# A change to a kernel

A Trainium2 kernel in Tile. Each change is traced through the code before it is run; then its result is given, and at the end why.

## The inputs

From the reference program:

~~~python
D_MODEL = 1024
BATCH = 1
SEQ = 256
DEPTH = 2
DEC_BATCH = 1
DEC_SEQ = 256
PAST_LEN = 128
GRID_W = 64
N_EVEN = (DEPTH + 1) // 2
N_ODD = DEPTH // 2
NA_HEADS = 8
NA_HEAD_DIM = 64
NA_WIDTH = NA_HEADS * NA_HEAD_DIM
NA_WIN_R = 8
NA_WIN_C = 16
SGU_WIDTH = 512
SGU_GROUPS = 4
SGU_GROUP_DIM = SGU_WIDTH // SGU_GROUPS
SGU_CHUNK = 128
MLA_HEADS = 8
MLA_Q_LORA = 256
MLA_KV_LORA = 128
MLA_NOPE = 64
MLA_ROPE = 32
MLA_V = 64
MLA_WIDTH = MLA_HEADS * MLA_V
MLA_Q_BLOCK = 128
ROPE_THETA = 10000.0
CONV_WIDTH = 512
CONV_K = 31
D_FF = 2816
FFN_CONV_K = 3
LN_EPS = 1e-5
RMS_EPS = 1e-6
ALPHA = (2 * DEPTH) ** 0.25
BETA = (8 * DEPTH) ** -0.25
EVEN_IN = 3 * NA_WIDTH + 2 * SGU_WIDTH
EVEN_MIX = NA_WIDTH + SGU_WIDTH
ODD_IN = MLA_Q_LORA + MLA_KV_LORA + MLA_ROPE + 2 * CONV_WIDTH
ODD_MIX = MLA_WIDTH + CONV_WIDTH
kernel_name = 'hybrid_natten_sgu_mla_conformer_encoder'
~~~

The reference program's inputs, by name, type and shape:

~~~text
x_prompt: float32 [1, 256, 1024]
x_sample: float32 [1, 256, 1024]
w_in_even: float32 [1, 1024, 2560]
rpb: float32 [1, 8, 15, 31]
sgu_ln_g: float32 [1, 512]
sgu_ln_b: float32 [1, 512]
sgu_w: float32 [1, 4, 128, 128]
sgu_b: float32 [1, 4, 128]
w_out_even: float32 [1, 1024, 1024]
w_in_odd: float32 [1, 1024, 1440]
q_norm_g: float32 [1, 256]
w_uq: float32 [1, 256, 768]
kv_norm_g: float32 [1, 128]
w_ukv: float32 [1, 128, 1024]
conv_w: float32 [1, 31, 512]
conv_b: float32 [1, 512]
conv_ln_g: float32 [1, 512]
conv_ln_b: float32 [1, 512]
w_out_odd: float32 [1, 1024, 1024]
ffn_w_up: float32 [2, 1024, 5632]
ffn_conv_w: float32 [2, 3, 5632]
ffn_conv_b: float32 [2, 5632]
ffn_w_down: float32 [2, 2816, 1024]
ln1_g: float32 [2, 1024]
ln1_b: float32 [2, 1024]
ln2_g: float32 [2, 1024]
ln2_b: float32 [2, 1024]
~~~

## The kernel

This version passes the check below. Parts that the changes do not touch are left out, as marked.

~~~python
from contextlib import ExitStack
import concourse.bass as bass
import concourse.tile as tile
from concourse import mybir
from concourse.masks import make_identity
# ... lines 6 to 11 stand in the diff
P = 128
D = 1024
KC = 8
S = 256
T = 512
NT = 4
ALPHA = 4.0 ** 0.25
# ... lines 19 to 24 stand in the diff
                  ("fw0", 44 * 4), ("fw1", 44 * 4), ("qg", 2), ("kvg", 1),
                  ("cw", 4 * 32), ("clg", 4), ("clb", 4)):
    PCOL[_name] = (_n, _w)
    _n += _w
NPAR = _n
class Ctx:
    pass
def bcast_rows(ap, offset, n):
    return bass.AP(ap.tensor, offset, [[0, P], [1, n]])
@with_exitstack
def tile_encoder(ctx: ExitStack, tc: tile.TileContext, I, O):
    nc = tc.nc
    const = ctx.enter_context(tc.tile_pool(name="const", bufs=1))
    rawp = ctx.enter_context(tc.tile_pool(name="rawp", bufs=4))
    wp = ctx.enter_context(tc.tile_pool(name="wp", bufs=12))
    actp = ctx.enter_context(tc.tile_pool(name="actp", bufs=30))
# ... lines 41 to 47 stand in the diff
        return f"{s}_{cnt[0]}"
    def act(shape, dt=F32, s="a"):
        return actp.tile(shape, dt, tag="act", name=nm(s))
    def tmp(shape, dt=F32, s="t"):
# ... lines 52 to 61 stand in the diff
        hi = wp.tile([P, 1024], F32R, tag="w", name=nm("whi"))
        nc.scalar.copy(out=hi[:, :n], in_=raw[:, :n])
        lo = wp.tile([P, 1024], F32R, tag="w", name=nm("wlo"))
        nc.vector.tensor_tensor(out=lo[:, :n], in0=raw[:, :n], in1=hi[:, :n].bitcast(F32), op=ALU.subtract)
        return hi, lo
    def split(dst, src, sl=slice(0, 512)):
        nc.scalar.copy(out=dst[:, 0, sl], in_=src)
        nc.vector.tensor_tensor(out=dst[:, 1, sl], in0=src, in1=dst[:, 0, sl].bitcast(F32), op=ALU.subtract)
    ident = const.tile([P, P], F32, name="ident")
    make_identity(nc, ident)
    par = const.tile([P, NPAR], F32, name="par")
    nc.scalar.dma_start(out=par, in_=I["par"])
    epsc = const.tile([P, 3], F32, name="epsc")
    nc.vector.memset(epsc[:, 0:1], LN_EPS)
    nc.vector.memset(epsc[:, 1:2], RMS_EPS)
    nc.vector.memset(epsc[:, 2:3], -0.5)
    def pc(name, i):
        o, _ = PCOL[name]
        return par[:, o + i:o + i + 1]
    def gemm_feat(ps, hi, lo, xT, seqs=(0, 1), n=KC):
        if len(seqs) == 2:
            tsl = slice(0, T)
        else:
            tsl = slice(seqs[0] * S, seqs[0] * S + S)
        for k in range(n):
            xh, xl = xT[k][:, 0, tsl], xT[k][:, 1, tsl]
            wh, wl = hi[:, k * P:(k + 1) * P], lo[:, k * P:(k + 1) * P]
            mm(ps[:, tsl], wh, xh, k == 0, False)
            mm(ps[:, tsl], wh, xl, False, False)
            mm(ps[:, tsl], wl, xh, False, k == n - 1)
    def gemm_tok(pss, xk, t, hi, lo, slices, first, last):
        xh, xl = xk[:, 0, t * P:(t + 1) * P], xk[:, 1, t * P:(t + 1) * P]
        for ps, sl in zip(pss, slices):
            n = sl.stop - sl.start
            mm(ps[:, :n], xh, hi[:, sl], first, False)
            mm(ps[:, :n], xh, lo[:, sl], False, False)
        for ps, sl in zip(pss, slices):
            n = sl.stop - sl.start
            mm(ps[:, :n], xl, hi[:, sl], False, last)
    def rstd_of(var, eps):
        r = small(2, "rstd")
        nc.vector.tensor_scalar(out=r[:, 0:1], in0=var, scalar1=eps, scalar2=None, op0=ALU.add)
        nc.gpsimd.tensor_tensor(out=r[:, 1:2], in0=r[:, 0:1], in1=epsc[:, 2:3], op=ALU.pow)
        return r[:, 1:2]
    def stats(srcs):
        st = sp.tile([P, 2, 6], F32, tag="st", bufs=4, name=nm("st"))
        for i, s_ in enumerate(srcs):
            nc.vector.bn_stats(out=st[:, i, :], in_=s_)
        mv = small(2, "mv")
        nc.vector.bn_aggr(out=mv, in_=st[:, :len(srcs), :])
        return mv[:, 0:1], rstd_of(mv[:, 1:2], LN_EPS)
    def normalize(out, src, mu, rstd):
        nc.vector.tensor_scalar(out=out, in0=src, scalar1=mu, scalar2=rstd, op0=ALU.subtract, op1=ALU.mult)
    xscr = [nc.dram_tensor(f"xscr{i}", (NT, P, D), F32, kind="Internal").ap() for i in range(3)]
# ... lines 116 to 146 stand in the diff
        banks = {}
        for t in range(NT):
# ... lines 149 to 155 stand in the diff
            if q == 1:
                sl = slice(s * S, s * S + S)
                for k in range(KC):
                    if s == 0:
                        xT.append(act([P, 2, T], F32R, "xT"))
                    src = banks[k // 2][:, (k % 2) * S:(k % 2) * S + S]
# ... lines 162 to 214 stand in the diff
            x = act([P, 2, T], F32R, "xT")
            split(x, xr[:, :T])
            xT.append(x)
            hi, lo = wload(I["wug"][k], 1024)
            for c in range(4):
                sl = slice(c * P, (c + 1) * P)
                mm(psu[c], hi[:, sl], x[:, 0, :], k == 0, False)
                mm(psu[c], hi[:, sl], x[:, 1, :], False, False)
                mm(psu[c], lo[:, sl], x[:, 0, :], False, k == KC - 1)
            for t in range(NT):
                gemm_tok([psg[t]], x, t, hi, lo, [slice(512, 1024)], k == 0, k == KC - 1)
        sgr = act([P, 1024], s="sgr")
        nc.gpsimd.dma_start(out=sgr, in_=bcast_rows(I["sgu_rows"], 0, 1024))
        sgb = act([P, 1024], s="sgb")
        nc.gpsimd.dma_start(out=sgb[:, :512], in_=bcast_rows(I["sgu_rows"], 1024, 512))
        nc.gpsimd.dma_start(out=sgb[:, 512:], in_=I["sgu_wT"])
        uT, vt = [], []
        for i in range(2):
            uT.append(act([P, 2, 512], s="uT"))
            vt.append(act([P, 2, 512], s="vt"))
        for c in range(4):
            nc.scalar.activation(out=uT[c // 2][:, c % 2, :], in_=psu[c], func=AF.Gelu_apprx_tanh)
        for t in range(NT):
            v = vt[t // 2][:, t % 2, :]
            nc.scalar.activation(out=v, in_=psg[t], func=AF.Gelu_apprx_tanh)
            mu, rstd = stats([v])
# ... lines 241 to 246 stand in the diff
            for kk in range(2):
                k = 2 * k2 + kk
                for t in range(NT):
                    gemm_tok([psv[t]], xT[k], t, hi, lo, [slice(kk * 512, kk * 512 + 512)], k == 0, k == KC - 1)
# ... lines 251 to 269 stand in the diff
                hi, lo = wload(I["wqk"][:, 2 * p + j].rearrange("p k n -> p (k n)"), 1024)
# ... lines 271 to 357 stand in the diff
            for kk in range(2):
# ... lines 359 to 364 stand in the diff
            a = tmp([P, nh, 32], s="ra")
            b = tmp([P, nh, 32], s="rb")
            nc.vector.tensor_tensor(out=a, in0=src, in1=rope[:, q, 0:1, :].broadcast_to([P, nh, 32]), op=ALU.mult)
            nc.vector.tensor_tensor(out=b[:, :, 0:16], in0=src[:, :, 16:32],
                                    in1=rope[:, q, 1:2, 0:16].broadcast_to([P, nh, 16]), op=ALU.mult)
            nc.vector.tensor_tensor(out=b[:, :, 16:32], in0=src[:, :, 0:16],
# ... lines 371 to 378 stand in the diff
                ss = small(1, "ss")
                nc.scalar.activation(out=c[:, o:o + w], in_=psc[t][:, o:o + w], func=AF.Square, accum_out=ss)
                v = small(1, "v")
                nc.vector.tensor_scalar(out=v, in0=ss, scalar1=1.0 / w, scalar2=None, op0=ALU.mult)
                rstd = rstd_of(v, RMS_EPS)
                nc.vector.tensor_scalar(out=c[:, o:o + w], in0=psc[t][:, o:o + w], scalar1=rstd, scalar2=None,
                                        op0=ALU.mult)
            apply_rope(c[:, None, 384:416], psc[t][:, None, 384:416], t % 2, 1)
            for i in range(3):
                nc.tensor.transpose(ct_ps[i][:, t * P:(t + 1) * P], c[:, i * P:(i + 1) * P], ident)
            nc.tensor.transpose(ct_ps[3][0:32, t * P:(t + 1) * P], c[:, 384:416], ident)
        for i in range(3):
            xv = tmp([P, 512], s="cv")
# ... lines 392 to 468 stand in the diff
        last_up = None
        banks = {}
        order = [[(0, 1)], ] + [[(j,)] for j in range(2, NPAIR)]
        loaded = {}
        def conv(ps, ch):
            c = tmp([P, 2, S], s="cv")
            pv = ps.rearrange("p (s t) -> p s t", s=2)
            nc.scalar.activation(out=c, in_=pv, func=AF.Identity, scale=pc(fw, ch * 4 + 1), bias=pc(fw, ch * 4 + 3))
            nc.vector.scalar_tensor_tensor(out=c[:, :, 1:S], in0=pv[:, :, 0:S - 1], scalar=pc(fw, ch * 4),
                                           in1=c[:, :, 1:S], op0=ALU.mult, op1=ALU.add)
            nc.vector.scalar_tensor_tensor(out=c[:, :, 0:S - 1], in0=pv[:, :, 1:S], scalar=pc(fw, ch * 4 + 2),
                                           in1=c[:, :, 0:S - 1], op0=ALU.mult, op1=ALU.add)
            return c
        def evac(j, psg, psv):
            cg = conv(psg, 2 * j)
            cv = conv(psv, 2 * j + 1)
            nc.scalar.activation(out=cg, in_=cg, func=AF.Silu)
            nc.vector.tensor_tensor(out=cg, in0=cg, in1=cv, op=ALU.mult)
            g = act([P, 2, T], F32R, "gT")
            split(g, cg.rearrange("p s t -> p (s t)"))
            gT.append(g)
        def load(j):
            out = []
            for v in range(2):
                hi, lo = wload(wu[:, j, v].rearrange("p k n -> p (k n)"), 1024)
                out.append((bank(pA, "up"), hi, lo))
            return out
        head = [load(0), load(1)]
        for s in range(2):
            for hd in head:
                for ps, hi, lo in hd:
# ... lines 500 to 512 stand in the diff
                gemm_tok([psB[t]], gT[k], t, *w0[k], halves[1:], k == 0, False)
        psA = [bank(pA, "dn0") for _ in range(NT)]
        for k in range(2):
            for t in range(NT):
                gemm_tok([psA[t]], gT[k], t, *w0[k], halves[:1], k == 0, False)
        NL = 4
        after = None
        for k in range(2, NPAIR - NL):
            w = wload(wd[k], 1024)
# ... lines 522 to 528 stand in the diff
            for i in range(NL):
                gemm_tok([psA[t], psB[t]], gT[NPAIR - NL + i], t, *w[i], halves, False, i == NL - 1)
# ... lines 531 to 549 stand in the diff
        nc.vector.tensor_tensor(out=res.x[t], in0=res.x[t], in1=res.rows[1], op=ALU.add)
        nc.sync.dma_start(out=O["y"][t], in_=res.x[t])
def layout(inp):
    import numpy as np
    f = {k: np.asarray(v) for k, v in inp.items()}
    a = {}
    x = np.concatenate([f["x_prompt"][0], f["x_sample"][0]], axis=0)
    a["x"] = x.reshape(NT, P, D)
    a["xT"] = x.T.reshape(KC, P, T)
    wi = f["w_in_even"][0]
    a["wug"] = wi[:, 1536:2560].reshape(KC, P, 1024)
    a["wv"] = wi[:, 1024:1536].reshape(KC, P, 512).transpose(1, 0, 2)
    a["wqk"] = wi[:, :1024].reshape(KC, P, 2, 4, P).transpose(1, 3, 2, 0, 4).reshape(P, 8, KC, P)
    for i, n in enumerate(("w_out_even", "w_out_odd")):
        a[f"wout{i}"] = f[n][0].reshape(KC, P, 2, 512).transpose(1, 2, 0, 3)
    for l in range(2):
        a[f"wup{l}"] = f["ffn_w_up"][l].reshape(KC, P, 2, NPAIR, P).transpose(1, 3, 2, 0, 4)
        a[f"wdn{l}"] = f["ffn_w_down"][l].reshape(NPAIR, P, D)
    wo = f["w_in_odd"][0]
    a["wglu"] = wo[:, 416:].reshape(KC, P, 2, 4, P).transpose(1, 3, 2, 0, 4)
    a["wc"] = wo[:, :416].reshape(KC, P, 416).transpose(1, 0, 2)
    a["wuq"] = f["w_uq"][0].reshape(2, P, 768).transpose(1, 0, 2)
    a["wukv"] = f["w_ukv"][0].reshape(P, 8, 2, 64).transpose(0, 2, 1, 3).reshape(P, 1024)
    def cols(v):
        return v.reshape(-1, P).T
    par = []
    for n in ("ln1_g0", "ln1_b0", "ln2_g0", "ln2_b0", "ln1_g1", "ln1_b1"):
        par.append(cols(f[n[:-1]][int(n[-1])]))
    for l in range(2):
        w = np.concatenate([f["ffn_conv_w"][l], f["ffn_conv_b"][l][None]], axis=0)
        w = w.reshape(4, 2, NPAIR, P).transpose(3, 2, 1, 0)
        par.append(w.reshape(P, -1))
    par.append(cols(f["q_norm_g"][0]))
    par.append(cols(f["kv_norm_g"][0]))
    w = np.concatenate([f["conv_w"][0], f["conv_b"][0][None]], axis=0)
    par.append(w.reshape(32, 4, P).transpose(2, 1, 0).reshape(P, -1))
    par.append(cols(f["conv_ln_g"][0]))
    par.append(cols(f["conv_ln_b"][0]))
    a["par"] = np.concatenate(par, axis=1)
    a["rows"] = np.stack([f["ln1_g"][0], f["ln1_b"][0], f["ln2_g"][0], f["ln2_b"][0],
                          f["ln1_g"][1], f["ln1_b"][1], f["ln2_g"][1], f["ln2_b"][1]])
    a["sgu_rows"] = np.concatenate([f["sgu_ln_g"][0], f["sgu_ln_b"][0], f["sgu_b"][0].reshape(-1)])[None]
    a["sgu_wT"] = f["sgu_w"][0].transpose(2, 0, 1).reshape(P, 512)
    rp = np.pad(f["rpb"][0][:, 4:11], ((0, 0), (0, 0), (48, 48)), mode="edge")
    win = np.lib.stride_tricks.sliding_window_view(rp, 64, axis=2)
    a["rpb"] = win[:, :, ::-1, :].transpose(2, 0, 1, 3)
    c = np.arange(64)
    c0 = np.clip(c - 8, 0, 48)
    ok = (c[None, :] >= c0[:, None]) & (c[None, :] < c0[:, None] + 16)
    m = np.where(ok, np.float32(0), np.float32(-1e30)).astype(np.float32)
    a["mask"] = np.concatenate([m, m], axis=0)
    pos = np.arange(S, dtype=np.float32)
# ... lines 602 to 604 left out
    r = np.stack([np.concatenate([co, co], 1), np.concatenate([-si, si], 1)], axis=1)
    a["rope"] = r.reshape(2, P, 2, 32).transpose(1, 0, 2, 3).astype(np.float32)
    return {k: np.ascontiguousarray(v) for k, v in a.items()}
def kernel(**inputs):
# ... lines 609 to 613 left out
    I = {k: nc.dram_tensor("in_" + k, v.shape, mybir.dt.from_np(v.dtype), kind="ExternalInput").ap()
         for k, v in arrays.items()}
    O = {"y": nc.dram_tensor("out_y", (NT, P, D), F32, kind="ExternalOutput").ap()}
    with tile.TileContext(nc) as tc:
        tile_encoder(tc, I, O)
    r = run_bass_kernel_spmd(nc, [{"in_" + k: v for k, v in arrays.items()}], core_ids=[0])
    y = np.asarray(r.results[0]["out_y"]).reshape(2, 1, S, D)
    return y[0], y[1]
~~~

## The check

Each version is built for the chip and then run in the instruction-level simulator with its race detector on. The run must end, and the outputs must be finite and agree with the reference within bounds. A version can fail by a data race, a semaphore race, a deadlock, NaN or inf, wrong values, a read of memory that it has not written, or a refusal by the build. The simulator fills memory that was never written with NaN and refuses most reads of bytes that still belong to an earlier tile. Tile gives a tile its slot at its first write; tiles of one tag take their slots in the order in which the code first writes them, while other ready work may be reordered; a deadlock over slots is found when the kernel is built. The race detector takes semaphore waits and drains, with what follows from them, as order. Queue order serves between TensorE's matmuls and transposes, except in the row-tile case below; on another engine it does not order a compute instruction's write after an earlier compute instruction's read, whatever the distance. It also counts as data races, when nothing orders them, two engines on one PSUM bank and 32-partition quadrant, reads included; two matmuls from different row tiles of one tiling mode into one bank and quadrant; and two Pool instructions in which different Q7 cores both read or both write the same 16 partitions, the cores being counted from each operand's start partition. A wait on an engine's compute instruction covers its earlier compute instructions. Most reads of SBUF or PSUM bytes last written under another tensor's name are refused, padding included.

## Change 1, to the kernel above

~~~diff
--- before.py
+++ after.py
@@ -6,6 +6,7 @@
 from concourse._compat import with_exitstack
 F32 = mybir.dt.float32
 F32R = mybir.dt.float32r
+BF16 = mybir.dt.bfloat16
 AF = mybir.ActivationFunctionType
 ALU = mybir.AluOpType
 AX = mybir.AxisListType
@@ -19,6 +20,7 @@
 LN_EPS = 1e-5
 RMS_EPS = 1e-6
 NPAIR = 22
+NPOOL = 12
 PCOL = {}
 _n = 0
 for _name, _w in (("ln1_g0", 8), ("ln1_b0", 8), ("ln2_g0", 8), ("ln2_b0", 8), ("ln1_g1", 8), ("ln1_b1", 8),
@@ -41,7 +43,8 @@
     tp = ctx.enter_context(tc.tile_pool(name="tp", bufs=8))
     sp = ctx.enter_context(tc.tile_pool(name="sp", bufs=24))
     pA = ctx.enter_context(tc.tile_pool(name="pA", bufs=4, space=bass.MemoryType.PSUM))
-    pB = ctx.enter_context(tc.tile_pool(name="pB", bufs=4, space=bass.MemoryType.PSUM))
+    pB = ctx.enter_context(tc.tile_pool(name="pB", bufs=2, space=bass.MemoryType.PSUM))
+    pC = ctx.enter_context(tc.tile_pool(name="pC", bufs=2, space=bass.MemoryType.PSUM))
     cnt = [0]
     def nm(s):
         cnt[0] += 1
@@ -52,10 +55,23 @@
         return tp.tile(shape, dt, tag="tmp", name=nm(s))
     def small(w, s="s"):
         return sp.tile([P, w], F32, tag="small", name=nm(s))
+    class Ring:
+        def __init__(self, n, s):
+            self.t = [act([P, 2, 512], s=s) for _ in range(n)]
+            self.i = 0
+        def get(self):
+            j = self.i % (2 * len(self.t))
+            self.i += 1
+            return self.t[j // 2][:, j % 2, :].rearrange("p (a k) -> p a k", a=2)
     def bank(pool, s="ps"):
         return pool.tile([P, 512], F32, tag="b", name=nm(s))
+    last_mm = [None]
     def mm(out, lhsT, rhs, first, last):
-        nc.tensor.matmul(out=out, lhsT=lhsT, rhs=rhs, start=first, stop=last)
+        last_mm[0] = nc.tensor.matmul(out=out, lhsT=lhsT, rhs=rhs, start=first, stop=last)
+    def after_mm(ins, m):
+        tc.add_manual_dep(ins.ins, m.ins.name,
+                          mybir.DependencyInfo(mybir.DependencyClass.Sync, mybir.DependencyReason.DATA),
+                          reason="paced")
     def wload(src, n):
         raw = rawp.tile([P, 1024], F32, tag="raw", name=nm("raw"))
         nc.sync.dma_start(out=raw[:, :n], in_=src)
@@ -116,31 +132,35 @@
     class Res:
         def __init__(self, src, gi, after):
             self.x = []
+            self.sm = [small(4, "sm") for _ in range(NT)]
             self.rows = act([P, 1024], s="rowg"), act([P, 1024], s="rowb")
-            self.r = [None] * NT
             for t in range(NT):
                 x = act([P, 1024], s="xres")
-                ins = nc.gpsimd.dma_start(out=x, in_=src[t])
-                self.dep(ins, after)
+                after_mm(nc.gpsimd.dma_start(out=x, in_=src[t]), after)
                 self.x.append(x)
             for row, j in zip(self.rows, (0, 1)):
-                ins = nc.gpsimd.dma_start(out=row, in_=bcast_rows(I["rows"], (2 * gi + j) * D, D))
-                self.dep(ins, after)
-        def dep(self, ins, after):
-            if after is not None:
-                tc.add_manual_dep(ins.ins, after.ins.name,
-                                  mybir.DependencyInfo(mybir.DependencyClass.Sync, mybir.DependencyReason.DATA),
-                                  reason="late residual")
+                after_mm(nc.gpsimd.dma_start(out=row, in_=bcast_rows(I["rows"], (2 * gi + j) * D, D)), after)
         def add(self, t, ps, half):
             sl = slice(half * 512, half * 512 + 512)
             nc.vector.scalar_tensor_tensor(out=self.x[t][:, sl], in0=self.x[t][:, sl], scalar=ALPHA, in1=ps,
-                                           op0=ALU.mult, op1=ALU.add)
+                                           op0=ALU.mult, op1=ALU.add, accum_out=self.sm[t][:, half:half + 1])
+        def stat(self, t):
+            sm, x = self.sm[t], self.x[t]
+            nc.vector.tensor_scalar(out=sm[:, 2:3], in0=sm[:, 0:1], scalar1=sm[:, 1:2], scalar2=-1.0 / D,
+                                    op0=ALU.add, op1=ALU.mult)
+            junk = tmp([P, 1024], BF16, s="junk")
+            nc.scalar.activation(out=junk, in_=x, func=AF.Square, bias=sm[:, 2:3], accum_out=sm[:, 3:4])
+            v = small(2, "v")
+            nc.vector.tensor_scalar(out=v[:, 0:1], in0=sm[:, 3:4], scalar1=1.0 / D, scalar2=LN_EPS,
+                                    op0=ALU.mult, op1=ALU.add)
+            nc.gpsimd.tensor_tensor(out=v[:, 1:2], in0=v[:, 0:1], in1=epsc[:, 2:3], op=ALU.pow)
+            return sm[:, 2:3], v[:, 1:2]
         def norm(self, t):
             x = self.x[t]
-            mu, rstd = stats([x[:, 0:512], x[:, 512:1024]])
-            normalize(x, x, mu, rstd)
-        def affine(self, t):
-            nc.gpsimd.tensor_tensor(out=self.x[t], in0=self.x[t], in1=self.rows[0], op=ALU.mult)
+            nmu, rstd = self.stat(t)
+            nc.vector.tensor_scalar(out=x, in0=x, scalar1=nmu, scalar2=rstd, op0=ALU.add, op1=ALU.mult)
+        def affine(self, t, after):
+            after_mm(nc.gpsimd.tensor_tensor(out=self.x[t], in0=self.x[t], in1=self.rows[0], op=ALU.mult), after)
             nc.gpsimd.tensor_tensor(out=self.x[t], in0=self.x[t], in1=self.rows[1], op=ALU.add)
     def ln_to_feat(res, gname, bname, scr):
         xT = []
@@ -149,7 +169,7 @@
             s, q = divmod(t, 2)
             res.norm(t)
             if q == 0:
-                banks = [bank(pB, "lnT") for _ in range(4)]
+                banks = [bank(pB if i < 2 else pC, "lnT") for i in range(4)]
             for k in range(KC):
                 nc.tensor.transpose(banks[k // 2][:, (k % 2) * S + q * P:(k % 2) * S + q * P + P],
                                     res.x[t][:, k * P:(k + 1) * P], ident)
@@ -162,53 +182,49 @@
                     g, b = pc(gname, k), pc(bname, k)
                     xv = tmp([P, S], s="xv")
                     nc.scalar.activation(out=xv, in_=src, func=AF.Identity, scale=g, bias=b)
-                    nc.vector.tensor_copy(out=xT[k][:, 0, sl], in_=xv)
+                    nc.scalar.activation(out=xT[k][:, 0, sl], in_=src, func=AF.Identity, scale=g, bias=b)
                     nc.vector.tensor_tensor(out=xT[k][:, 1, sl], in0=xv, in1=xT[k][:, 0, sl].bitcast(F32),
                                             op=ALU.subtract)
-        for t in range(NT):
-            res.affine(t)
-            nc.gpsimd.dma_start(out=scr[t], in_=res.x[t])
-        return xT
-    def out_proj(wname, mixT, groups, src, gi, after, late=()):
-        res = Res(src, gi, after)
-        W = I[wname]
-        full = [slice(0, 512)]
-        def load(half, g):
+        def spill():
+            for t in range(NT):
+                res.affine(t, last_mm[0])
+                nc.gpsimd.dma_start(out=scr[t], in_=res.x[t])
+        return xT, spill
+    class OutProj:
+        def __init__(self, wname, mixT, g0, g1):
+            self.W, self.mixT, self.g = I[wname], mixT, (g0, g1)
+            self.ps = [None, None]
+        def load(self, half, g):
             out = {}
             for j in range(0, 4, 2):
-                hi, lo = wload(W[:, half, g[j]:g[j] + 2, :].rearrange("p k n -> p (k n)"), 1024)
+                hi, lo = wload(self.W[:, half, g[j]:g[j] + 2, :].rearrange("p k n -> p (k n)"), 1024)
                 for jj in range(2):
                     out[g[j] + jj] = (hi[:, jj * 512:(jj + 1) * 512], lo[:, jj * 512:(jj + 1) * 512])
             return out
-        g0, g1 = groups
-        ps0 = [bank(pA, "op0") for _ in range(NT)]
-        w = load(0, g0)
-        for k in g0:
-            for t in range(NT):
-                gemm_tok([ps0[t]], mixT[k], t, w[k][0], w[k][1], full, k == g0[0], False)
-        for f in late:
-            f()
-        ps1 = [bank(pB, "op1") for _ in range(NT)]
-        w = load(1, g0)
-        for k in g0:
-            for t in range(NT):
-                gemm_tok([ps1[t]], mixT[k], t, w[k][0], w[k][1], full, k == g0[0], False)
-        w = load(0, g1)
-        for k in g1:
-            for t in range(NT):
-                gemm_tok([ps0[t]], mixT[k], t, w[k][0], w[k][1], full, False, k == g1[-1])
-        for t in range(NT):
-            res.add(t, ps0[t], 0)
-        w = load(1, g1)
-        for t in range(NT):
-            for k in g1:
-                gemm_tok([ps1[t]], mixT[k], t, w[k][0], w[k][1], full, False, k == g1[-1])
-            res.add(t, ps1[t], 1)
-        return res
+        def step(self, k, t, half, w):
+            gemm_tok([self.ps[half][t]], self.mixT[k], t, w[k][0], w[k][1], [slice(0, 512)],
+                     k == self.g[0][0], k == self.g[1][-1])
+        def first(self, half):
+            self.ps[half] = [bank(pA, "op0") for _ in range(NT)] if half == 0 else dn_banks()
+            w = self.load(half, self.g[0])
+            for k in self.g[0]:
+                for t in range(NT):
+                    self.step(k, t, half, w)
+        def second(self, src, gi):
+            res = Res(src, gi, last_mm[0])
+            w = [self.load(h, self.g[1]) for h in range(2)]
+            for t in range(NT):
+                for h in range(2):
+                    for k in self.g[1]:
+                        self.step(k, t, h, w[h])
+                    res.add(t, self.ps[h][t], h)
+            return res
+    def dn_banks():
+        return [bank(pB if t < 2 else pC, "dn1") for t in range(NT)]
     def even_mixer():
         xT = []
         psu = [bank(pA, "u") for _ in range(4)]
-        psg = [bank(pB, "g") for _ in range(4)]
+        psg = dn_banks()
         for k in range(KC):
             xr = rawp.tile([P, 1024], F32, tag="raw", name=nm("xraw"))
             nc.sync.dma_start(out=xr[:, :T], in_=I["xT"][k])
@@ -241,6 +257,33 @@
             normalize(v, v, mu, rstd)
             nc.gpsimd.tensor_tensor(out=v, in0=v, in1=sgr[:, 0:512], op=ALU.mult)
             nc.gpsimd.tensor_tensor(out=v, in0=v, in1=sgr[:, 512:1024], op=ALU.add)
+        mask = const.tile([P, 64], F32, name="mask")
+        nc.gpsimd.dma_start(out=mask, in_=I["mask"])
+        mixT = [None] * 8
+        biases = []
+        for p in range(4):
+            bias = act([P, 2, 2, 4, 64], s="bias")
+            for qt in range(2):
+                for rr in range(2):
+                    rq = 2 * qt + rr
+                    nc.gpsimd.dma_start(out=bias[rr * 64:rr * 64 + 64, :, qt].rearrange("p h r c -> p h (r c)"),
+                                        in_=I["rpb"][:, 2 * p:2 * p + 2, 3 - rq:7 - rq, :].rearrange(
+                                            "p h r c -> p h (r c)"))
+            bv = bias.rearrange("p a b c d -> p (a b c) d")
+            nc.gpsimd.tensor_tensor(out=bv, in0=bv, in1=mask[:, None, :].broadcast_to([P, 16, 64]), op=ALU.add)
+            biases.append(bias)
+        def sgu(g):
+            ps = bank(pC, "sg")
+            for n in range(NT):
+                mm(ps[:, n * P:(n + 1) * P], vt[n // 2][:, n % 2, g * P:(g + 1) * P],
+                   sgb[:, 512 + g * P:512 + (g + 1) * P], True, True)
+            m = tmp([P, 512], s="sgm")
+            nc.vector.tensor_tensor(out=m.rearrange("p (n q) -> p n q", n=4),
+                                    in0=ps.rearrange("p (n q) -> p n q", n=4),
+                                    in1=sgb[:, None, g * P:(g + 1) * P].broadcast_to([P, 4, P]), op=ALU.add)
+            nc.vector.tensor_tensor(out=m, in0=m, in1=uT[g // 2][:, g % 2, :], op=ALU.mult)
+            mixT[4 + g] = act([P, 2, T], F32R, "mixT")
+            split(mixT[4 + g], m)
         psv = [bank(pA, "v") for _ in range(NT)]
         for k2 in range(4):
             hi, lo = wload(I["wv"][:, 2 * k2:2 * k2 + 2, :].rearrange("p k n -> p (k n)"), 1024)
@@ -251,19 +294,11 @@
         V = [act([P, 2, 512], s="V") for _ in range(2)]
         for t in range(NT):
             nc.scalar.copy(out=V[t // 2][:, t % 2, :], in_=psv[t])
-        mask = const.tile([P, 64], F32, name="mask")
-        nc.gpsimd.dma_start(out=mask, in_=I["mask"])
-        mixT = [None] * 8
+        for g in range(4):
+            sgu(g)
+        er, PTr = Ring(2, "er"), Ring(2, "PTr")
         for p in range(4):
-            bias = act([P, 2, 2, 4, 64], s="bias")
-            for qt in range(2):
-                for rr in range(2):
-                    rq = 2 * qt + rr
-                    nc.gpsimd.dma_start(out=bias[rr * 64:rr * 64 + 64, :, qt].rearrange("p h r c -> p h (r c)"),
-                                        in_=I["rpb"][:, 2 * p:2 * p + 2, 3 - rq:7 - rq, :].rearrange(
-                                            "p h r c -> p h (r c)"))
-            bv = bias.rearrange("p a b c d -> p (a b c) d")
-            nc.gpsimd.tensor_tensor(out=bv, in0=bv, in1=mask[:, None, :].broadcast_to([P, 16, 64]), op=ALU.add)
+            bias = biases[p]
             qk = act([P, 2, T], s="qk")
             for j in range(2):
                 ps = bank(pA, "qk")
@@ -271,87 +306,96 @@
                 gemm_feat(ps, hi, lo, xT)
                 nc.scalar.copy(out=qk[:, j, :], in_=ps)
             mixT[p] = act([P, 2, T], F32R, "mixT")
-            def post(ps, h, bias=bias):
-                sc = tmp([P, 2, S], s="sc")
+            def post(ps, h, sc, bias=bias):
                 nc.vector.scalar_tensor_tensor(out=sc, in0=ps, scalar=0.125,
                                                in1=bias[:, h].rearrange("p a r c -> p a (r c)"),
                                                op0=ALU.mult, op1=ALU.add)
                 return sc
             attention(p, lambda h: qk[h * 64:(h + 1) * 64, 0, :], lambda h: qk[h * 64:(h + 1) * 64, 1, :],
-                      V, mixT[p], post, 1.0)
-        for g in range(4):
-            ps = bank(pA, "sg")
-            for n in range(NT):
-                mm(ps[:, n * P:(n + 1) * P], vt[n // 2][:, n % 2, g * P:(g + 1) * P],
-                   sgb[:, 512 + g * P:512 + (g + 1) * P], True, True)
-            m = tmp([P, 512], s="sgm")
-            nc.vector.tensor_tensor(out=m.rearrange("p (n q) -> p n q", n=4),
-                                    in0=ps.rearrange("p (n q) -> p n q", n=4),
-                                    in1=sgb[:, None, g * P:(g + 1) * P].broadcast_to([P, 4, P]), op=ALU.add)
-            nc.vector.tensor_tensor(out=m, in0=m, in1=uT[g // 2][:, g % 2, :], op=ALU.mult)
-            mixT[4 + g] = act([P, 2, T], F32R, "mixT")
-            split(mixT[4 + g], m)
-        return out_proj("wout0", mixT, ([4, 5, 6, 7], [0, 1, 2, 3]), I["x"], 0, None)
-    def attention(p, qh, kh, V, mix, post, scale):
+                      V, mixT[p], post, er, PTr)
+        flush_pv()
+        op = OutProj("wout0", mixT, [4, 5, 6, 7], [0, 1, 2, 3])
+        op.first(0)
+        op.first(1)
+        return op.second(I["x"], 0)
+    pend = []
+    def attention(p, qh, kh, V, mix, post, er, PTr):
         for s in range(2):
-            PT = act([P, 2, 2, S], s="PT")
+            PT = [PTr.get(), PTr.get()]
             pss = [bank(pB, "s").rearrange("p (a k) -> p a k", a=2) for _ in range(2)]
             for qt in range(2):
                 for h in range(2):
                     mm(pss[h][:, qt, :], qh(h)[:, s * S + qt * P:s * S + qt * P + P], kh(h)[:, s * S:s * S + S],
                        True, True)
             for h in range(2):
-                sc = post(pss[h], h)
-                mx = small(2, "mx")
-                nc.vector.tensor_reduce(out=mx, in_=sc, axis=AX.X, op=ALU.max)
+                e = er.get()
+                sc = post(pss[h], h, e)
                 nmx = small(2, "nmx")
-                nc.vector.tensor_scalar(out=nmx, in0=mx, scalar1=-scale, scalar2=None, op0=ALU.mult)
+                nc.vector.tensor_reduce(out=nmx, in_=sc, axis=AX.X, op=ALU.max, negate=True)
                 rs = small(2, "rs")
-                e = tmp([P, 2, S], s="e")
                 for qt in range(2):
-                    nc.scalar.activation(out=e[:, qt, :], in_=sc[:, qt, :], func=AF.Exp, scale=scale,
+                    nc.scalar.activation(out=e[:, qt, :], in_=sc[:, qt, :], func=AF.Exp,
                                          bias=nmx[:, qt:qt + 1], accum_out=rs[:, qt:qt + 1])
                 ri = small(2, "ri")
                 nc.vector.reciprocal(out=ri, in_=rs)
                 for qt in range(2):
                     nc.gpsimd.tensor_scalar(out=e[:, qt, :], in0=e[:, qt, :], scalar1=ri[:, qt:qt + 1], scalar2=None,
                                             op0=ALU.mult)
-                pt = bank(pB, "pt")
+                pt = bank(pC, "pt")
                 for kc in range(2):
                     for qt in range(2):
                         nc.tensor.transpose(pt[:, (2 * kc + qt) * P:(2 * kc + qt + 1) * P],
                                             e[:, qt, kc * P:(kc + 1) * P], ident)
-                nc.scalar.copy(out=PT[:, h], in_=pt.rearrange("p (k q) -> p k q", k=2))
-            pv = bank(pB, "pv")
-            for kc in range(2):
-                for h in range(2):
-                    mm(pv[h * 64:(h + 1) * 64, :S], V[s][:, kc, (2 * p + h) * 64:(2 * p + h + 1) * 64], PT[:, h, kc, :],
-                       kc == 0, kc == 1)
-            split(mix, pv[:, :S], slice(s * S, s * S + S))
-    def odd_mixer(xT):
-        CT = 4
-        dpad = []
-        for i in range(CT):
+                nc.scalar.copy(out=PT[h], in_=pt.rearrange("p (k q) -> p k q", k=2))
+            def pv_stage(s=s, PT=PT):
+                pv = bank(pC, "pv")
+                for kc in range(2):
+                    for h in range(2):
+                        mm(pv[h * 64:(h + 1) * 64, :S], V[s][:, kc, (2 * p + h) * 64:(2 * p + h + 1) * 64],
+                           PT[h][:, kc, :], kc == 0, kc == 1)
+                split(mix, pv[:, :S], slice(s * S, s * S + S))
+            flush_pv()
+            pend.append(pv_stage)
+    def flush_pv():
+        while pend:
+            pend.pop()()
+    def odd_mixer(xT, spill):
+        dpad = [None] * 4
+        def glu(idx, by_seq):
             pss = []
-            for j in range(2):
-                ps = bank(pA, "glu")
-                hi, lo = wload(I["wglu"][:, i, j].rearrange("p k n -> p (k n)"), 1024)
-                pss.append((ps, hi, lo))
-            if i < 2:
+            for i in idx:
+                for j in range(2):
+                    hi, lo = wload(I["wglu"][:, i, j].rearrange("p k n -> p (k n)"), 1024)
+                    pss.append((bank(pA, "glu"), hi, lo))
+            if by_seq:
                 for s in range(2):
                     for ps, hi, lo in pss:
                         gemm_feat(ps, hi, lo, xT, (s,))
             else:
                 for ps, hi, lo in pss:
                     gemm_feat(ps, hi, lo, xT)
-            sg = tmp([P, 512], s="sig")
-            nc.scalar.activation(out=sg, in_=pss[1][0], func=AF.Sigmoid)
-            d = act([P, 2, S + 30], s="dpad")
-            nc.gpsimd.memset(d[:, :, 0:15], 0.0)
-            nc.gpsimd.memset(d[:, :, S + 15:S + 30], 0.0)
-            nc.vector.tensor_tensor(out=d[:, :, 15:15 + S], in0=pss[0][0].rearrange("p (s t) -> p s t", s=2),
-                                    in1=sg.rearrange("p (s t) -> p s t", s=2), op=ALU.mult)
-            dpad.append(d)
+            for n, i in enumerate(idx):
+                sg = tmp([P, 512], s="sig")
+                nc.scalar.activation(out=sg, in_=pss[2 * n + 1][0], func=AF.Sigmoid)
+                d = act([P, 2, S + 30], s="dpad")
+                nc.gpsimd.memset(d[:, :, 0:15], 0.0)
+                nc.gpsimd.memset(d[:, :, S + 15:S + 30], 0.0)
+                nc.vector.tensor_tensor(out=d[:, :, 15:15 + S], in0=pss[2 * n][0].rearrange("p (s t) -> p s t", s=2),
+                                        in1=sg.rearrange("p (s t) -> p s t", s=2), op=ALU.mult)
+                dpad[i] = d
+            for i in idx:
+                if i % 2 == 0:
+                    acc.append(act([P, 2, 2, S], s="acc"))
+                    acc2.append(act([P, 2, 2, S], s="acc2"))
+                a, a2 = acc[-1][:, i % 2], acc2[-1][:, i % 2]
+                nc.vector.tensor_scalar(out=a, in0=dpad[i][:, :, 0:S], scalar1=pc("cw", i * 32),
+                                        scalar2=pc("cw", i * 32 + 31), op0=ALU.mult, op1=ALU.add)
+                nc.scalar.activation(out=a2, in_=dpad[i][:, :, 31 - NPOOL:31 - NPOOL + S], func=AF.Copy,
+                                     scale=pc("cw", i * 32 + 31 - NPOOL))
+        acc, acc2 = [], []
+        pr_ring = Ring(1, "pr")
+        glu((0, 1), True)
+        spill()
         psc = [bank(pA, "c") for _ in range(NT)]
         for k2 in range(4):
             hi, lo = wload(I["wc"][:, 2 * k2:2 * k2 + 2, :].rearrange("p k n -> p (k n)"), 832)
@@ -359,6 +403,7 @@
                 k = 2 * k2 + kk
                 for t in range(NT):
                     gemm_tok([psc[t]], xT[k], t, hi, lo, [slice(kk * 416, kk * 416 + 416)], k == 0, k == KC - 1)
+        glu((2,), False)
         rope = const.tile([P, 2, 2, 32], F32, name="rope")
         nc.gpsimd.dma_start(out=rope, in_=I["rope"])
         def apply_rope(out, src, q, nh):
@@ -371,8 +416,8 @@
                                     in1=rope[:, q, 1:2, 16:32].broadcast_to([P, nh, 16]), op=ALU.mult)
             nc.vector.tensor_tensor(out=out, in0=a, in1=b, op=ALU.add)
         cT = [act([P, 2, T], F32R, "cT") for _ in range(3)]
-        krT = act([P, T], s="krT")
-        ct_ps = [bank(pB, "cT") for _ in range(4)]
+        kT = [act([P, 2, T], s="kT") for _ in range(4)]
+        ct_ps = dn_banks()
         for t in range(NT):
             c = tmp([P, 416], s="cn")
             for i, (o, w) in enumerate(((0, 256), (256, 128))):
@@ -392,77 +437,83 @@
             g = pc("qg", i) if i < 2 else pc("kvg", 0)
             nc.scalar.activation(out=xv, in_=ct_ps[i], func=AF.Copy, scale=g)
             split(cT[i], xv)
-        nc.scalar.copy(out=krT[64:96, :], in_=ct_ps[3][0:32, :])
+        for i in range(4):
+            nc.scalar.copy(out=kT[i][64:96, :, :], in_=ct_ps[3][0:32, None, :].broadcast_to([32, 2, T]))
         wq = [wload(I["wuq"][:, k, :], 768) for k in range(2)]
         qT = [act([P, 2, T], s="qT") for _ in range(4)]
-        kT = [act([P, 2, T], s="kT") for _ in range(4)]
-        qtoks = []
         for t in range(NT):
             qtok = act([P, 8, 96], s="qtok")
             for hf in range(2):
-                ps = bank(pA, "q")
+                ps = bank(pB, "q")
                 for k in range(2):
                     gemm_tok([ps], cT[k], t, wq[k][0], wq[k][1], [slice(hf * 384, hf * 384 + 384)], k == 0, k == 1)
                 pv = ps[:, :384].rearrange("p (h d) -> p h d", h=4)
                 nc.scalar.copy(out=qtok[:, hf * 4:hf * 4 + 4, 0:64], in_=pv[:, :, 0:64])
                 apply_rope(qtok[:, hf * 4:hf * 4 + 4, 64:96], pv[:, :, 64:96], t % 2, 4)
-            qtoks.append(qtok)
+                ps = bank(pC, "qt")
+                for h in range(4):
+                    nc.tensor.transpose(ps[0:96, h * P:(h + 1) * P], qtok[:, hf * 4 + h, :], ident)
+                for h2 in range(2):
+                    nc.scalar.activation(out=qT[hf * 2 + h2][0:96, :, t * P:(t + 1) * P],
+                                         in_=ps[0:96, h2 * S:h2 * S + S].rearrange("p (h q) -> p h q", h=2),
+                                         func=AF.Copy, scale=96 ** -0.5)
         wkv = wload(I["wukv"], 1024)
         V = [act([P, 2, 512], s="V1") for _ in range(2)]
         for t in range(NT):
-            ps = bank(pA, "v1")
+            ps = bank(pB, "v1")
             gemm_tok([ps], cT[2], t, wkv[0], wkv[1], [slice(512, 1024)], True, True)
             nc.scalar.copy(out=V[t // 2][:, t % 2, :], in_=ps)
         for h in range(8):
-            ps = bank(pA, "k1")
+            ps = bank(pC, "k1")
             wh, wl = wkv[0][:, h * 64:(h + 1) * 64], wkv[1][:, h * 64:(h + 1) * 64]
             mm(ps[0:64, :], wh, cT[2][:, 0, :], True, False)
             mm(ps[0:64, :], wh, cT[2][:, 1, :], False, False)
             mm(ps[0:64, :], wl, cT[2][:, 0, :], False, True)
             nc.scalar.copy(out=kT[h // 2][0:64, h % 2, :], in_=ps[0:64, :])
-            nc.scalar.copy(out=kT[h // 2][64:96, h % 2, :], in_=krT[64:96, :])
-            ps = bank(pB, "q1")
-            for t in range(NT):
-                nc.tensor.transpose(ps[0:96, t * P:(t + 1) * P], qtoks[t][:, h, :], ident)
-            nc.vector.tensor_copy(out=qT[h // 2][0:96, h % 2, :], in_=ps[0:96, :])
+        glu((3,), False)
+        er, PTr = Ring(2, "er"), Ring(2, "PTr")
         mixT = [None] * 8
         for p in range(4):
             mixT[p] = act([P, 2, T], F32R, "mixT")
             attention(p, lambda h: qT[p][0:96, h, :], lambda h: kT[p][0:96, h, :], V, mixT[p],
-                      lambda ps, h: ps, 96 ** -0.5)
-        acc = []
-        for i in range(CT):
-            a = act([P, 2, S], s="acc")
-            nc.vector.tensor_scalar(out=a, in0=dpad[i][:, :, 0:S], scalar1=pc("cw", i * 32), scalar2=pc("cw", i * 32 + 31),
-                                    op0=ALU.mult, op1=ALU.add)
-            for j in range(1, 31):
+                      lambda ps, h, e: ps, er, PTr)
+        flush_pv()
+        op = OutProj("wout1", mixT, [0, 1, 2, 3], [4, 5, 6, 7])
+        op.first(0)
+        for i in range(4):
+            a, a2 = acc[i // 2][:, i % 2], acc2[i // 2][:, i % 2]
+            for j in range(1, 31 - NPOOL):
                 nc.vector.scalar_tensor_tensor(out=a, in0=dpad[i][:, :, j:j + S], scalar=pc("cw", i * 32 + j), in1=a,
                                                op0=ALU.mult, op1=ALU.add)
-            acc.append(a)
+            for j in range(32 - NPOOL, 31):
+                pr = pr_ring.get()
+                nc.scalar.activation(out=pr, in_=dpad[i][:, :, j:j + S], func=AF.Copy, scale=pc("cw", i * 32 + j))
+                nc.gpsimd.tensor_tensor(out=a2, in0=a2, in1=pr, op=ALU.add)
+            nc.vector.tensor_tensor(out=a, in0=a, in1=a2, op=ALU.add)
         def conv_ln():
-            back = [bank(pB, "cb") for _ in range(2)]
             for c in range(4):
                 mixT[4 + c] = act([P, 2, T], F32R, "mixT")
             ns = []
             for t in range(NT):
                 s, q = divmod(t, 2)
-                ps = bank(pB, "ct")
+                ps = bank(pC, "ct")
                 for c in range(4):
-                    nc.tensor.transpose(ps[:, c * P:(c + 1) * P], acc[c][:, s, q * P:(q + 1) * P], ident)
+                    nc.tensor.transpose(ps[:, c * P:(c + 1) * P], acc[c // 2][:, c % 2, s, q * P:(q + 1) * P], ident)
                 mu, rstd = stats([ps])
                 n = tmp([P, 512], s="cnm")
                 normalize(n, ps, mu, rstd)
                 ns.append(n)
             for c in range(4):
-                ps = bank(pB, "cb")
+                ps = bank(pC, "cb")
                 for t in range(NT):
                     nc.tensor.transpose(ps[:, t * P:(t + 1) * P], ns[t][:, c * P:(c + 1) * P], ident)
                 y = tmp([P, 512], s="cy")
                 nc.scalar.activation(out=y, in_=ps, func=AF.Silu, scale=pc("clg", c), bias=pc("clb", c))
                 split(mixT[4 + c], y)
         conv_ln()
-        return out_proj("wout1", mixT, ([0, 1, 2, 3], [4, 5, 6, 7]), xscr[1], 2, None)
-    def ffn(l, xT, src, gi):
+        op.first(1)
+        return op.second(xscr[1], 2)
+    def ffn(l, xT, spill, src, gi):
         wu, wd = I[f"wup{l}"], I[f"wdn{l}"]
         fw = f"fw{l}"
         gT = []
@@ -500,13 +551,14 @@
                     gemm_feat(ps, hi, lo, xT, (s,))
         for j in range(2):
             evac(j, head[j][0][0], head[j][1][0])
+        spill()
         for j in range(2, NPAIR):
             hd = load(j)
             for ps, hi, lo in hd:
                 gemm_feat(ps, hi, lo, xT)
             evac(j, hd[0][0], hd[1][0])
         halves = (slice(0, 512), slice(512, 1024))
-        psB = [bank(pB, "dn1") for _ in range(NT)]
+        psB = dn_banks()
         w0 = [wload(wd[k], 1024) for k in range(2)]
         for k in range(2):
             for t in range(NT):
@@ -522,7 +574,7 @@
             for t in range(NT):
                 gemm_tok([psA[t], psB[t]], gT[k], t, *w, halves, False, False)
             if k == 10:
-                after = nc_last()
+                after = last_mm[0]
         res = Res(src, gi, after)
         w = [wload(wd[k], 1024) for k in range(NPAIR - NL, NPAIR)]
         for t in range(NT):
@@ -531,19 +583,13 @@
             res.add(t, psA[t], 0)
             res.add(t, psB[t], 1)
         return res
-    last_mm = [None]
-    _mm = mm
-    def mm(out, lhsT, rhs, first, last):
-        last_mm[0] = nc.tensor.matmul(out=out, lhsT=lhsT, rhs=rhs, start=first, stop=last)
-    def nc_last():
-        return last_mm[0]
     res = even_mixer()
-    xT = ln_to_feat(res, "ln1_g0", "ln1_b0", xscr[0])
-    res = ffn(0, xT, xscr[0], 1)
-    xT = ln_to_feat(res, "ln2_g0", "ln2_b0", xscr[1])
-    res = odd_mixer(xT)
-    xT = ln_to_feat(res, "ln1_g1", "ln1_b1", xscr[2])
-    res = ffn(1, xT, xscr[2], 3)
+    xT, spill = ln_to_feat(res, "ln1_g0", "ln1_b0", xscr[0])
+    res = ffn(0, xT, spill, xscr[0], 1)
+    xT, spill = ln_to_feat(res, "ln2_g0", "ln2_b0", xscr[1])
+    res = odd_mixer(xT, spill)
+    xT, spill = ln_to_feat(res, "ln1_g1", "ln1_b1", xscr[2])
+    res = ffn(1, xT, spill, xscr[2], 3)
     for t in range(NT):
         res.norm(t)
         nc.vector.tensor_tensor(out=res.x[t], in0=res.x[t], in1=res.rows[0], op=ALU.mult)
~~~

### Trace

1. Hunks in order.
- `BF16`, `NPOOL = 12`: constants.
- PSUM: `pB` drops to 2 banks, `pC` is new with 2; 4+2+2 = 8 banks.
- `Ring` hands out halves of `act` tiles; `mm` records `last_mm`; `after_mm` adds a Sync edge.
- `Res`: `self.sm` takes four `small` tiles; `add` gains `accum_out`; `stat` uses a BF16 `junk`; `affine` is paced.
- `ln_to_feat`: banks split over `pB`/`pC`; the hi copy moves to ScalarE; `spill` is deferred.
- `OutProj` and `dn_banks` replace `out_proj`.
- `even_mixer`: four `bias` tiles and `sgu` move earlier; rings `er`, `PTr`.
- `attention`: `negate=True`, no scale, `pv_stage` deferred through `pend`.
- `odd_mixer`: `glu` split into calls, convolution split into `acc`/`acc2`, `kT` rope broadcast, `qT` scaled at the copy, `op.first(0)` before the convolution.
- `ffn`: `spill()`, `dn_banks()`, `last_mm[0]`.

2. SBUF space. Per partition: rawp 16 KiB, wp 48, actp 30×4 = 120, tp 8×2 = 16. `junk` is 1024×2 B = 2 KiB, the existing `tmp` size. Ring, `acc` and `acc2` tiles are 4 KiB. No pool grows.

3. Is `last_mm[0]` ever None in `after_mm`? Every `Res` and every `spill()` follows matmuls, and in `ffn` `k == 10` lies in `range(2, 18)`. It always holds an instruction.

4. Does the act tag (30 slots) close a cycle in `even_mixer`? First writes: xT 8, sgr/sgb 2, uT/vt 4, bias 4 = 18. Then V 2 = 20 and mixT[4..7] = 24. By then sgr, sgb, uT and vt have only earlier readers, which leaves 18 that must stay. Rings add 4 = 22. Each p adds one `qk` and one `mixT[p]`, while `biases[p]` and `qk` retire, so the peak is about 24. It fits.

5. Act tag at the entry of `odd_mixer`. Alive: xT 8 and `res` 6 (x 4, rows 2, until `spill`) = 14. `glu((0, 1))` writes dpad 2, acc 1, acc2 1 = 18. `spill()` frees 6, leaving 12. `glu((2,))` adds dpad, acc, acc2 = 15. Write order afterwards: cT[0..2] = 18, kT[0..3] = 22 (the rope copy), qtok 23, qT[0], qT[1] 25, qT[2], qT[3] 27. Later qtok tiles need one or two slots and each is freed by its own transposes. V adds 2: 15+3+4+4+2 = 28. xT stays alive because `glu((3,), False)` reads it. dpad[3] makes 29, and its writer follows those matmuls. After them xT (8) and cT (3) retire: 18. Rings 4, mixT 4, pr 1 give 27; qT, kT, V and the rings then retire. `conv_ln` adds 4 and `Res` 6. The peak is 29 of 30.

Tile may reorder other ready work, so can a later tile steal a slot? Tiles of one tag are first written in code order, so `er` and `pr` cannot be written before dpad[3]. The `memset` of dpad[3] needs only one free slot, which exists. No cycle here.

6. PSUM pools in `odd_mixer`. pA: `glu((0, 1))` takes 4 banks, freed by sigmoid and multiply. `psc` takes 4. `glu((2,))` asks for two more pA banks, in code before the readers of `psc[t]`. Those readers need `tmp` and `small`. The `tmp` tile `sg` of `glu((2,))` comes earlier in the code than `cn`, `ra`, `rb`, under the same tag "tmp".

7. Following that order. `psc = [bank(pA, "c") for _ in range(NT)]` holds all four pA slots once the `wc` matmuls start. Each `psc[t]` is released only after all its readers finish. Its readers are `nc.scalar.activation(out=c[:, o:o + w], in_=psc[t][:, o:o + w], func=AF.Square, ...)`, the `tensor_scalar` into `c`, and `apply_rope`, which writes `ra` and `rb`. All of these outputs are `tmp` tiles: `c = tmp([P, 416], s="cn")`.

In code order the previous "tmp" tile is `sg = tmp([P, 512], s="sig")` of `glu((2,), False)`, first written by `nc.scalar.activation(out=sg, in_=pss[2 * n + 1][0], func=AF.Sigmoid)`. That instruction reads a "glu" bank of pA, written by `gemm_feat(ps, hi, lo, xT)`, which needs a free pA slot. The chain is:
- the "glu" bank needs a release of some `psc[t]`;
- that release needs the first write of `c`;
- `c` is first written only after `sg`, by the order within one tag;
- `sg` needs the "glu" bank.

This is a cycle. No pA slot is spare: `bufs=4`, four `psc` tiles, and the "glu" banks cannot be written before `psc` since they share tag "b" of pA. The old code ran all four GLU groups before `psc`, so no pA request stood between `psc` and its readers. The line `glu((2,), False)` is added directly after the `wc` loop, and nothing printed breaks the chain.

8. Earlier places that could fail at build before scheduling. `Res.second` passes valid operands. `pB` with two `pss` banks is freed by `post` or the Exp; `pt` and `pv` rotate through pC, each released by a copy or `split`. `mixT[p]` is first written by the deferred `split`, after the next ring writes, which wait on nothing from it. In `even_mixer`, `sgu` banks in pC wait for `psg[2]`, `psg[3]`, freed by the Gelu earlier in the code. `op.first(1)` takes all of pB and pC after `flush_pv()` or `conv_ln()`. None of these loops back.

9. New operand forms. `accum_out` on `scalar_tensor_tensor`, `negate=True` on `tensor_reduce`, and ScalarE writing F32R with pointer scale and bias: the Trainium skill does not say whether the builder takes the first two in this form. The BF16 `junk` output sits beside an fp32 accumulator `sm[:, 3:4]`. These stay open as a possible refusal and carry no verdict. The `kT[i][64:96, :, :]` copy broadcasts along a free dimension only, with partitions taken from dim 0, as the Trainium skill's page "SBUF — State Buffer" requires.

10. Values, briefly. The DVE taps are 0 and 1..18; `a2` starts with tap 19 and adds `range(20, 31)`; all 31 taps are covered once. The scale `96 ** -0.5` moves onto `qT`, including the rope part, and the Exp drops it; the even path keeps 0.125 in `post`. `pv_stage` binds `s` and `PT` by default and `p`, `V`, `mix` by closure of its own call. `PTr` has four views, two per stage, with one stage pending: s=0 uses 0,1, s=1 uses 2,3, and stage s=0 is flushed before views 0,1 are rewritten. `sm[:, 2:3]` is −(sum0+sum1)/D, and Square with that bias gives the centred sum.

11. Small tag (24 slots). `self.sm` holds four tiles from `add` to `norm`; the rest are short-lived. `sm[0..3]` are first written in t order with no other small tile in between, so nothing blocks.

12. Weighing. The cycle of step 7 rests on printed lines and on the per-tag write order, holds on every schedule, and is met when the kernel is built, before any simulation could show a race or a wrong value. A refusal of one of the operand forms in step 9 is possible only. The forecast is a deadlock over pA slots at `glu((2,), False)`.

Verdict before the run: it deadlocks (chance of passing: 10 in 100).

### Result

The version deadlocked.

~~~text
DeadlockException: Deadlock detected!
Tile glu_723_4649 (needed by I-4657, InstMatmult from kernel.py::70) is waiting for a slot of tag 'b' of pool 'pA' (bufs=4); all of that tag's slots are held by c_704_4519, c_705_4520, c_706_4521, c_707_4522.
Tile whi_850_5117 (needed by I-5118, InstTensorCopy from kernel.py::79) is waiting for a slot of tag 'w' of pool 'wp' (bufs=12); all of that tag's slots are held by whi_721_4645, whi_725_4652, whi_783_4854, whi_786_4860, whi_829_5042, whi_846_5110, wlo_722_4647, wlo_726_4654, wlo_784_4856, wlo_787_4862, wlo_830_5044, wlo_847_5112.
Tile raw_1000_5864 (needed by I-5865, InstDMACopy from kernel.py::77) is waiting for a slot of tag 'raw' of pool 'rawp' (bufs=4); all of that tag's slots are held by raw_849_5115, raw_955_5534, raw_958_5540, raw_997_5858.
If the tiles on a line above must be live at the same time, raise bufs= for their tag or give some of them another tag.
  line 663, in kernel: with tile.TileContext(nc) as tc:
~~~

## Trying a fix

Step 7 found this fault. Tile glu_723_4649 is the first bank of `glu((2,), False)`; c_704_4519 to c_707_4522 are the four `psc` banks filling pA's bufs=4. The waits of wp and rawp follow from it. The call can stand after the readers of `psc`.

~~~diff
--- before.py
+++ after.py
@@ -404,5 +404,4 @@
                 for t in range(NT):
                     gemm_tok([psc[t]], xT[k], t, hi, lo, [slice(kk * 416, kk * 416 + 416)], k == 0, k == KC - 1)
-        glu((2,), False)
         rope = const.tile([P, 2, 2, 32], F32, name="rope")
         nc.gpsimd.dma_start(out=rope, in_=I["rope"])
@@ -440,4 +439,5 @@
         for i in range(4):
             nc.scalar.copy(out=kT[i][64:96, :, :], in_=ct_ps[3][0:32, None, :].broadcast_to([32, 2, T]))
+        glu((2,), False)
         wq = [wload(I["wuq"][:, k, :], 768) for k in range(2)]
         qT = [act([P, 2, T], s="qT") for _ in range(4)]
~~~

All readers of `psc` now come before the new pA requests, and their `tmp` tiles before `sg`, so the cycle is gone. The act peak stays at 29 of 30, since `dpad[2]`, `acc` and `acc2` only come after cT and kT. At `glu((3,), False)` wp needs at most 10 of 12. The main risk is a hidden second fault, such as the meaning of `accum_out` on `scalar_tensor_tensor` or a race; a pass is more likely than not. Chance of passing: 66 in 100.

The patched version passed the check.

The run confirms that one moved call suffices for the check; the patched version was not run on a chip. The patch cures the fault, giving up only the early place of `glu((2,), False)`, ahead of the `psc` readers. Directly after `spill()` is another place, untested. "The act peak stays at 29 of 30" is false: `er` may be first written while xT is live, which makes 30.

## Why change 1 failed

The work that frees a slot must not depend, through data or through the write order of a tag, on the tile that waits for that slot, unless another slot of the tag can come free. The order within one tag comes from the check's rule, which here ties the "tmp" tiles to code order. In the kernel before the change, every GLU group stood before `psc`, so no `pA` request came between those banks and their readers.

On a chip. The build stops while the instructions are being ordered, so no program exists and nothing reaches a chip.

The trace in hindsight. Step 7 decided it, and its chain holds.

Step 5 is false in "The peak is 29 of 30": `er.get()` cycles four views over both `er` tiles, and `post` is `lambda ps, h, e: ps`, so the Exp can first-write `er` while xT is live; 29 plus one reaches 30, which still fits. Its "its writer follows those matmuls" does not hold for the slot either: the first write of dpad[3] is `nc.gpsimd.memset(d[:, :, 0:15], 0.0)`, which waits on none of those matmuls. In step 8, `second` is a method of `OutProj`, not of `Res`. The operand doubts of step 9 are settled for the check: the patched version keeps those forms and passed.

To carry over. When a call that takes slots of a pool is moved between a set of tiles that fills that pool and the readers that free them, check whether those readers first write tiles of a tag that the moved call writes earlier, with an instruction that needs one of the slots it waits for; if so, the slots wait in a cycle.
